# Two-layer token mixer with attention, gated recurrence, long convolution and merge

A Trainium2 kernel in Tile, and a series of changes to it. Each change is traced through the code, then its result is given.

The kernel runs two layers over 512 tokens, four token tiles of 128. In each layer it normalises the input, runs four branches (MLA, GLA, Hyena, neighbourhood attention), merges them under tanh gates and projects the result onto the residual. The weights that `piece` loads arrive on the sync queue as `raw` pieces and are split into `wh` and `wl`, so that three matmuls on the tensor engine stand for one product. PSUM is shared by `pmm`, `pa`, `pt` and `py`, eight banks in all; the scalar and vector engines read the results into SBUF pools with a fixed slot count per tag. Waits come from the traced reads and writes of each tile, and `step` inside `piece` advances queued `ada_rows` generators between the weight loads.

## The inputs

The reference program's inputs, by name, type and shape:

~~~text
x: float32 [1, 256, 1024]
c: float32 [1, 1024]
ctx: float32 [1, 256, 1024]
c_ctx: float32 [1024]
ada_w: float32 [2, 1024, 3072]
ada_b: float32 [2, 3072]
pre_g: float32 [2, 1024]
post_g: float32 [2, 1024]
w_in: float32 [2, 1024, 10688]
mla_q_norm: float32 [2, 256]
mla_w_uq: float32 [2, 256, 768]
mla_kv_norm: float32 [2, 128]
mla_w_ukv: float32 [2, 128, 1024]
na_rpb: float32 [2, 8, 15, 31]
hy_conv_w: float32 [2, 3, 1536]
hy_conv_b: float32 [2, 1536]
hy_pe_w1: float32 [2, 33, 64]
hy_pe_b1: float32 [2, 64]
hy_pe_freq: float32 [2, 2, 64]
hy_pe_w2: float32 [2, 64, 64]
hy_pe_b2: float32 [2, 64]
hy_pe_w3: float32 [2, 64, 2048]
hy_skip: float32 [2, 2, 512]
gla_wg2: float32 [2, 2, 16, 256]
gla_bg: float32 [2, 2, 256]
gla_norm: float32 [2, 128]
w_branch: float32 [2, 4, 512, 1024]
w_out: float32 [2, 1024, 1024]
~~~

## The kernel

This version passes the check below. Parts that the changes do not touch are left out, as marked.

~~~python
import math
from contextlib import ExitStack
import numpy as np
import concourse.bass as bass
import concourse.tile as tile
from concourse import mybir
F32 = mybir.dt.float32
F32R = mybir.dt.float32r
U8 = mybir.dt.uint8
AF = mybir.ActivationFunctionType
ALU = mybir.AluOpType
AX = mybir.AxisListType
P = 128
D = 1024
KT = D // P
SEQ = 256
CTX = 256
NTOK = CTX + SEQ
DEPTH = 2
GRID_W = 64
EPS = 1e-6
CHUNK = 64
IN_LAYOUT = (
# ... lines 24 to 26 left out
Z_NAMES = ("mla_z", "na_z", "hy_z", "gla_z")
def _start(name):
    a = 0
    for n, w in IN_LAYOUT:
        if n == name:
            return a
        a += w
    raise KeyError(name)
def _chunks():
    out = {"A": np.concatenate([np.arange(0, 416), np.arange(_start("gla_glr"), _start("gla_glr") + 32)])}
    for name, at in (
        [(z, _start(z)) for z in Z_NAMES]
        + [(f"na_{c}", _start("na_qkv") + 512 * i) for i, c in enumerate("qkv")]
        + [(f"hy_{c}", _start("hy_proj") + 512 * i) for i, c in enumerate(("x1", "x2", "u"))]
        + [("gla_qk", _start("gla_qk")), ("gla_v", _start("gla_v"))]
        + [(f"merge{i}", _start("merge") + 512 * i) for i in range(8)]
    ):
        out[name] = np.arange(at, at + 512)
    return out
CHUNKS = _chunks()
# ... lines 47 to 50 left out
W_TOTAL = _o
PAR = {}
# ... lines 53 to 57 left out
NPAR = _o
# ... lines 59 to 99 left out
def _layout(x, c, ctx, c_ctx, ada_w, ada_b, pre_g, post_g, w_in, mla_q_norm, mla_w_uq, mla_kv_norm, mla_w_ukv, na_rpb,
            hy_conv_w, hy_conv_b, hy_pe_w1, hy_pe_b1, hy_pe_freq, hy_pe_w2, hy_pe_b2, hy_pe_w3, hy_skip, gla_wg2, gla_bg,
            gla_norm, w_branch, w_out):
    L = DEPTH
    f32 = np.float32
    d = {}
    d["xin"] = np.concatenate([ctx[0], x[0]], axis=0).reshape(4, P, D)
    d["cc"] = np.stack([c[0].reshape(KT, P).T, c_ctx.reshape(KT, P).T], axis=2)
    d["ada_w"] = ada_w
    d["ada_b"] = np.repeat(ada_b.reshape(L, 3, 4, 256), 32, axis=2)
    d["post_g"] = post_g
    wi = []
# ... lines 112 to 118 left out
    def put(name, a):
        o, w = PAR[name]
        par[:, : a.shape[1], o : o + w] = a
    put("pre_g", pre_g.reshape(L, KT, P).transpose(0, 2, 1))
    put("q_norm", mla_q_norm.reshape(L, 2, P).transpose(0, 2, 1))
    put("kv_norm", mla_kv_norm.reshape(L, 1, P).transpose(0, 2, 1))
# ... lines 125 to 144 left out
    dcol = np.clip(jj[None, :] - jj[:, None], -15, 15) + 15
    bias = np.full((L, 8, 4, GRID_W, 4, GRID_W), f32(-1e30))
    for r in range(4):
        for rr in range(4):
            bias[:, :, r, :, rr, :] = np.where(inside, na_rpb[:, :, rr - r + 7][:, :, dcol], f32(-1e30))
    d["na_bias"] = bias.reshape(L, 8, 2, P, 256).transpose(0, 1, 3, 2, 4)
    d["w1"] = hy_pe_w1
    d["w2"] = hy_pe_w2
    d["w3"] = hy_pe_w3
    d["skip"] = hy_skip
    wg = np.zeros((L, 32, 2, 2, P), f32)
    for r in range(2):
        wg[:, 16 * r : 16 * r + 16, r] = gla_wg2[:, r].reshape(L, 16, 2, P)
    d["wg2"] = wg
    return {k: np.ascontiguousarray(v) for k, v in d.items()}
TWO_PI = 2.0 * math.pi
PI_C1 = 6.28125
PI_C2 = float(np.float32(TWO_PI - PI_C1))
PI_C3 = float(np.float32(TWO_PI - PI_C1 - PI_C2))
PI_MAX = 3.1415925
MAGIC = 12582912.0
class Block:
    def __init__(self, ctx, tc, dram, out):
        self.tc, self.nc, self.d, self.out = tc, tc.nc, dram, out
        pool = lambda name, bufs, **kw: ctx.enter_context(tc.tile_pool(name=name, bufs=bufs, **kw))
        self.const = pool("const", 1)
        self.small = pool("small", 1)
        self.hp = pool("hp", 1)
        self.mg = pool("mg", 4)
        self.raw = pool("raw", 2)
        self.wp = pool("wp", 5)
        self.gt = pool("gt", 6)
        self.gy = pool("gy", 4)
        self.s = pool("s", 19)
        self.tp = pool("tp", 16)
        self.tiny = pool("tiny", 6)
        self.dr = pool("dr", 1, space=bass.MemoryType.DRAM)
        self.pmm = pool("pmm", 2, space=bass.MemoryType.PSUM)
        self.pa = pool("pa", 3, space=bass.MemoryType.PSUM)
        self.pt = pool("pt", 2, space=bass.MemoryType.PSUM)
        self.py = pool("py", 1, space=bass.MemoryType.PSUM)
        self.n = 0
        self.queue = []
        self.ab = [self.small.tile([P, 2, 2, KT], F32, tag=f"ab{l}", name=f"ab{l}") for l in range(DEPTH)]
    def name(self, base):
        self.n += 1
        return f"{base}_{self.n}"
    def S(self, base="s", shape=(P, 512)):
        return self.s.tile(list(shape), F32, tag="s", name=self.name(base))
    def T(self, base="t", shape=(P, 512)):
        return self.tp.tile(list(shape), F32, tag="t", name=self.name(base))
    def t(self, cols, base="tiny"):
        return self.tiny.tile([P, cols], F32, tag=f"t{cols}", name=self.name(base))
    def ps(self, pool, base, shape=(P, 512)):
        return pool.tile(list(shape), F32, tag="ps", name=self.name(base))
    def mul(self, eng, out, a, b):
        eng.tensor_tensor(out=out, in0=a, in1=b, op=ALU.mult)
    def add(self, eng, out, a, b):
        eng.tensor_tensor(out=out, in0=a, in1=b, op=ALU.add)
    def sub(self, eng, out, a, b):
        eng.tensor_tensor(out=out, in0=a, in1=b, op=ALU.subtract)
    def stt(self, out, a, s, b, op0, op1):
        self.nc.vector.scalar_tensor_tensor(out=out, in0=a, scalar=s, in1=b, op0=op0, op1=op1)
    def ts(self, out, a, s1, op0, s2=None, op1=None, eng=None):
        kw = {} if op1 is None else {"op1": op1}
        (eng or self.nc.vector).tensor_scalar(out=out, in0=a, scalar1=s1, scalar2=s2, op0=op0, **kw)
    def mm(self, out, lhsT, rhs, start=True, stop=True, skip=False):
        self.nc.tensor.matmul(out, lhsT, rhs, start=start, stop=stop, skip_group_check=skip)
    def mm3(self, out, l, r, start, stop):
        self.mm(out, l[0], r[0], start=start, stop=False)
        self.mm(out, l[0], r[1], start=False, stop=False)
        self.mm(out, l[1], r[0], start=False, stop=stop)
    def tr(self, out, in_):
        self.nc.tensor.transpose(out, in_, self.ident)
    def rstd(self, ss, cols, scale=1.0):
        nc = self.nc
        m, r = self.t(cols, "ms"), self.t(cols, "rstd")
        nc.gpsimd.tensor_scalar(out=m, in0=ss, scalar1=scale, scalar2=EPS, op0=ALU.mult, op1=ALU.add)
        nc.gpsimd.tensor_tensor(out=r, in0=m, in1=self.mhalf[:, :cols], op=ALU.pow)
        return r
    def split(self, hi, lo, src, lo_eng=None):
        self.nc.scalar.copy(hi, src)
        self.sub(lo_eng or self.nc.vector, lo, src, hi.bitcast(F32))
    def piece(self, src, n):
        nc = self.nc
        raw = self.raw.tile([P, 2, 512], F32, tag="raw", name=self.name("raw"))
        nc.sync.dma_start(raw[:, :, :n], src.rearrange("(p k n) -> p k n", p=P, k=2))
        hi = self.wp.tile([P, 2, 512], F32R, tag="wh", name=self.name("wh"))
        lo = self.wp.tile([P, 2, 512], F32R, tag="wl", name=self.name("wl"))
        nc.scalar.copy(hi[:, :, :n], raw[:, :, :n])
        self.sub(nc.vector, lo[:, :, :n], raw[:, :, :n], hi.bitcast(F32)[:, :, :n])
        self.step()
        return hi, lo
    def chunk(self, l, name):
        n = len(CHUNKS[name])
        size = P * 2 * n
        o = CH_OFF[name]
        return [self.piece(self.d["w_in"][l, o + i * size : o + (i + 1) * size], n) for i in range(4)]
    def hT(self, s, kt, a, b):
        hi, lo = self.h[s]
        return hi[:, kt, a:b], lo[:, kt, a:b]
    def w(self, ws, kt, a, b):
        hi, lo = ws[kt // 2]
        return hi[:, kt % 2, a:b], lo[:, kt % 2, a:b]
    def proj_tok(self, ws, tt, a=0, b=512):
        ps = self.ps(self.pmm, "pj")
        for kt in range(KT):
            self.mm3(ps[:, a:b], self.hT(tt // 2, kt, (tt % 2) * P, (tt % 2 + 1) * P), self.w(ws, kt, a, b), kt == 0, kt == KT - 1)
        return ps
    def proj_chan(self, ws, ct, streams):
        ps = self.ps(self.pmm, "pc")
        for s in streams:
            for kt in range(KT):
                self.mm3(ps[:, s * 256 : s * 256 + 256], self.w(ws, kt, ct * P, ct * P + P), self.hT(s, kt, 0, 256), kt == 0, kt == KT - 1)
        return ps
    def setup(self):
        nc, d = self.nc, self.d
        C = self.const
        self.ident = C.tile([P, P], F32, tag="ident", name="ident")
        nc.sync.dma_start(self.ident, d["ident"])
        cc = C.tile([P, KT, 2], F32, tag="cc", name="cc")
        nc.sync.dma_start(cc, d["cc"])
        self.par = []
        for l in range(DEPTH):
            p = C.tile([P, NPAR], F32, tag=f"par{l}", name=f"par{l}")
            nc.scalar.dma_start(p, d["par"][l])
            self.par.append(p)
        self.mhalf = C.tile([P, 16], F32, tag="mhalf", name="mhalf")
        nc.gpsimd.memset(self.mhalf, -0.5)
        self.ones = C.tile([P, P], F32, tag="ones", name="ones")
        nc.gpsimd.memset(self.ones, 1.0)
        self.sv = C.tile([P, KT, 32], F32, tag="sv", name="sv")
        nc.gpsimd.memset(self.sv, 0.0)
        th = C.tile([P, KT, 2], F32, tag="th", name="th")
        nc.scalar.activation(th, cc, AF.Tanh, scale=0.5)
        self.ts(th, th, 0.5, ALU.mult, 0.5, ALU.add)
        self.mul(nc.vector, self.sv[:, :, 0:2], th, cc)
        self.dft = C.tile([P, 8, P], F32, tag="dft", name="dft")
        nc.scalar.dma_start(self.dft, d["dft"])
        self.scan_mask = C.tile([P, NTOK], F32, tag="scan_mask", name="scan_mask")
        nc.scalar.dma_start(self.scan_mask, d["scan_mask"])
        self.causal = C.tile([P, 2, P], U8, tag="causal", name="causal")
        nc.scalar.dma_start(self.causal, d["causal"])
        self.kr_tab = C.tile([P, 4, 2, 32], F32, tag="kr_tab", name="kr_tab")
        nc.scalar.dma_start(self.kr_tab, d["kr_tab"])
        self.filt = [self.dr.tile([2, 4, P, 512], F32, tag=f"filt{l}", name=f"filt{l}") for l in range(DEPTH)]
        self.gate = [self.dr.tile([2, D], F32, tag=f"gate{l}", name=f"gate{l}") for l in range(DEPTH)]
        self.xres = self.dr.tile([4, P, D], F32, tag="xres", name="xres")
    def pp(self, l, name, i=0, rows=P):
        o, _ = PAR[name]
        return self.par[l][:rows, o + i : o + i + 1]
    def ada_rows(self, l, part, wide=False):
        nc, d = self.nc, self.d
        rows = self.small.tile([P, 256], F32, tag="rows", name=self.name("rows"))
        nc.gpsimd.dma_start(rows, d["ada_b"][l, part])
        for kt in range(KT):
            pool, tag = ((self.wp, "wh"), (self.wp, "wl"), (self.raw, "raw"))[kt % 3] if wide else (self.raw, "raw")
            raw = pool.tile([P, D], F32, tag=tag, name=self.name("adaw"))
            nc.sync.dma_start(raw, d["ada_w"][l, kt * P : (kt + 1) * P, part * D : (part + 1) * D])
            ps = self.ps(self.pa, "ada")
            for j in range(4):
                self.mm(ps[32 * j : 32 * j + 32, 0:256], self.sv[:, kt, :], raw[:, j * 256 : j * 256 + 256])
            self.add(nc.vector, rows, rows, ps[:, 0:256])
            if kt < KT - 1:
                yield
        if part == 2:
            for v in range(2):
                for j in range(4):
                    nc.gpsimd.dma_start(self.gate[l][v, j * 256 : j * 256 + 256], rows[32 * j + v : 32 * j + v + 1, :])
            yield
            return
        ps = self.ps(self.pt, "adat")
        for b in range(2):
            self.tr(ps[:, b * P : b * P + P], rows[:, b * P : b * P + P])
        view = ps[:, 0:256].rearrange("p (b j w) -> p j b w", b=2, j=4)
        for v in range(2):
            dst = self.ab[l][:, v, part, :].rearrange("p (j b) -> p j b", j=4)
            src = view[:, :, :, v]
            if part == 0:
                nc.vector.tensor_copy(dst, src)
            else:
                o, w = PAR["pre_g"]
                pre = self.par[l][:, o : o + w].rearrange("p (j b) -> p j b", j=4)
                self.stt(dst, src, 1.0, pre, ALU.add, ALU.mult)
        yield
    def later(self, *gens):
        self.queue = [*self.queue, *gens]
    def step(self):
        while self.queue:
            try:
                next(self.queue[0])
                return
            except StopIteration:
                self.queue.pop(0)
    def gates(self, l, streams):
        nc, d = self.nc, self.d
        out = {s: [] for s in streams}
        for half in range(2):
# ... lines 343 to 345 left out
            for s in streams:
                g = self.S("gate")
                nc.gpsimd.dma_start(g, self.gate[l][1 - s : 2 - s, sl].to_broadcast([P, 512]))
                self.mul(nc.gpsimd, g, g, pg)
                out[s].append(g)
        return out
    def norm_in(self, s, xt, ab):
        nc = self.nc
        v = 1 - s
        hi = self.hp.tile([P, KT, 256], F32R, tag=f"hh{s}", name=self.name("hh"))
        lo = self.hp.tile([P, KT, 256], F32R, tag=f"hl{s}", name=self.name("hl"))
        xn = []
        for i in range(2):
            ss = self.t(1, "ss")
            a = [self.T("xn"), self.T("xn")]
            ss2 = self.t(2, "ss2")
            for j in range(2):
                nc.scalar.activation(a[j], xt[i][:, j * 512 : j * 512 + 512], AF.Square, accum_out=ss2[:, j : j + 1])
            self.add(nc.vector, ss, ss2[:, 0:1], ss2[:, 1:2])
            r = self.rstd(ss, 1, 1.0 / D)
            for j in range(2):
                self.ts(a[j], xt[i][:, j * 512 : j * 512 + 512], r, ALU.mult)
            xn.append(a)
        for q in range(4):
            ps = self.ps(self.pt, "ht", (P, 2, 256))
            for kk in range(2):
                kt = 2 * q + kk
                for i in range(2):
                    self.tr(ps[:, kk, i * P : i * P + P], xn[i][kt // 4][:, (kt % 4) * P : (kt % 4) * P + P])
            h32 = self.T("h32", (P, 2, 256))
            for kk in range(2):
                kt = 2 * q + kk
                self.ts(h32[:, kk, :], ps[:, kk, :], ab[:, v, 1, kt : kt + 1], ALU.mult, ab[:, v, 0, kt : kt + 1], ALU.add)
            self.split(hi[:, 2 * q : 2 * q + 2, :], lo[:, 2 * q : 2 * q + 2, :], h32)
        return hi, lo
    def sin_of(self, ps, l, bn, fn):
        nc = self.nc
        arg, k, r = (self.S("arg"), self.S("argk"), self.S("argr"))
        arg, k, r = arg[:64, 0:256], k[:64, 0:256], r[:64, 0:256]
        self.ts(arg, ps, self.pp(l, bn, 0, 64), ALU.add, self.pp(l, fn, 0, 64), ALU.mult)
        self.ts(k, arg, 1.0 / TWO_PI, ALU.mult, MAGIC, ALU.add)
        self.ts(k, k, MAGIC, ALU.subtract)
        self.stt(r, k, -PI_C1, arg, ALU.mult, ALU.add)
        self.stt(arg, k, -PI_C2, r, ALU.mult, ALU.add)
        self.stt(r, k, -PI_C3, arg, ALU.mult, ALU.add)
        self.ts(r, r, PI_MAX, ALU.min, -PI_MAX, ALU.max)
        nc.scalar.activation(arg, r, AF.Sin)
        return arg
    def filter_mlp(self, l):
        nc, d = self.nc, self.d
        pos = self.S("pos")
        nc.gpsimd.dma_start(pos[:33, 0:256], d["pos"])
        w = self.S("w12")
        nc.gpsimd.dma_start(w[:33, 0:64], d["w1"][l])
        nc.gpsimd.dma_start(w[:64, 64:128], d["w2"][l])
        ps = self.ps(self.pa, "f1")
        self.mm(ps[:64, 0:256], w[:33, 0:64], pos[:33, 0:256])
        a1 = self.sin_of(ps[:64, 0:256], l, "b1", "f1")
        ps = self.ps(self.pa, "f2")
        self.mm(ps[:64, 0:256], w[:64, 64:128], a1)
        a2 = self.sin_of(ps[:64, 0:256], l, "b2", "f2")
        return a2
    def filters(self, l):
        nc, d = self.nc, self.d
        a2 = self.filter_mlp(l)
        a2v = a2.rearrange("p (j e) -> p e j", e=2)
        win = [self.S("win"), self.S("win")]
        nc.gpsimd.dma_start(win[0], d["window"][0])
        nc.gpsimd.dma_start(win[1], d["window"][1])
        for n in range(2):
            f = {}
            for dr in range(2):
                w3 = self.S("w3")
                col = (n * 2 + dr) * 512
                nc.gpsimd.dma_start(w3[:64, :], d["w3"][l, :, col : col + 512])
                for e in range(2):
                    ps = self.ps(self.pa, "f3")
                    self.mm(ps, a2v[:, e, :], w3[:64, :])
                    f[dr, e] = self.S("filt")
                    self.mul(nc.vector, f[dr, e], ps, win[e])
            tot = self.ps(self.pt, "fsum")
            for i, key in enumerate(f):
                ab = self.S("fabs")
                nc.scalar.activation(ab, f[key], AF.Abs)
                self.mm(tot, self.ones, ab, i == 0, i == 3)
            rn = self.S("rn")
            self.ts(rn, tot, EPS, ALU.add)
            nc.vector.reciprocal(rn, rn)
            skip = self.S("skip")
            nc.gpsimd.dma_start(skip[:1, :], d["skip"][l, n : n + 1, :])
            nc.vector.memset(f[1, 0][:1, :], 0.0)
            for e in range(2):
                for dr in range(2):
                    self.mul(nc.vector, f[dr, e], f[dr, e], rn)
                if e == 0:
                    self.add(nc.vector, f[0, 0][:1, :], f[0, 0][:1, :], skip[:1, :])
                sm = self.S("fsm")
                self.add(nc.vector, sm, f[0, e], f[1, e])
                self.sub(nc.vector, f[0, e], f[0, e], f[1, e])
                f[1, e] = sm
            for im in range(2):
                src = (lambda e: f[1, e]) if im == 0 else (lambda e: f[0, e])
                po = self.ps(self.pa, "ho")
                self.mm(po, self.dft[:, 2 + im, :], src(1))
                pe = self.ps(self.pa, "he")
                self.mm(pe, self.dft[:, im, :], src(0))
                ho = self.S("ho")
                nc.scalar.copy(ho, po)
                a, b = self.S("ha"), self.S("hb")
                self.add(nc.vector, a, pe, ho)
                self.sub(nc.vector, b, pe, ho)
                nc.gpsimd.dma_start(self.filt[l][n, im], a)
                nc.gpsimd.dma_start(self.filt[l][n, 2 + im], b)
    def zgate(self, l, name, outs):
        nc = self.nc
        ws = self.chunk(l, name)
        g = []
        lo = outs[0] * 256
        for ct in range(4):
            ps = self.proj_chan(ws, ct, outs)
            t, z = self.S("zt"), self.S("zg")
            nc.scalar.activation(t[:, lo:], ps[:, lo:], AF.Tanh, scale=0.5)
            self.stt(z[:, lo:], t[:, lo:], 1.0, ps[:, lo:], ALU.add, ALU.mult)
            g.append(z)
        return g
    def ytiles(self):
        return (
            [self.gy.tile([P, 512], F32R, tag="gh", name=self.name("gh")) for _ in range(4)],
            [self.gy.tile([P, 512], F32R, tag="gl", name=self.name("gl")) for _ in range(4)],
        )
    def softmax(self, ps, nk, pt_out):
# ... lines 477 to 479 left out
        p = self.T("p")
        nc.scalar.activation(p[:, :nk], ps[:, :nk], AF.Exp, bias=mx, scale=1.0, accum_out=sm)
        nc.vector.reciprocal(rs, sm)
        self.ts(p[:, :nk], p[:, :nk], rs, ALU.mult)
# ... lines 484 to 487 left out
        for b in range(0, nb, 2):
            nc.scalar.copy(pt_out[b // 2], pt[:, b : b + 2, :])
    def attention(self, outs, qk, v, bias, ys, g, ct):
        nc = self.nc
        for s in outs:
# ... lines 493 to 495 left out
            for h in range(2):
                pt = [self.T("pt", (P, 2, 256)) for _ in range(nb // 2)]
                for i in range(2):
                    ps = self.ps(self.pa, "sc")
                    q, k = qk(h, s * 256 + i * P, nk)
                    self.mm(ps[:, :nk], q, k)
                    if s == 1 and bias is not None:
                        self.add(nc.vector, ps[:, 256:512], ps[:, 256:512], bias[h][:, i, :])
                    self.softmax(ps, nk, [t[:, :, i * P : i * P + P] for t in pt])
                pts.append(pt)
            py = self.ps(self.py, "y")
            for b in range(nb):
                for h in range(2):
                    self.mm(py[64 * h : 64 * h + 64, 0:256], v[b][:, ct * P + 64 * h : ct * P + 64 * h + 64], pts[h][b // 2][:, b % 2, :],
                            b == 0, b == nb - 1)
            self.gated(ys, g, ct, py[:, 0:256], slice(s * 256, s * 256 + 256))
    def gated(self, ys, g, ct, src, sl):
        nc = self.nc
        y = self.T("y32")
        self.mul(nc.vector, y[:, sl], src, g[ct][:, sl])
        self.split(ys[0][ct][:, sl], ys[1][ct][:, sl], y[:, sl], nc.gpsimd)
    def mla_latents(self, l, outs):
        nc = self.nc
        ws = self.chunk(l, "A")
        full = 0 in outs
        self.cqT = [self.S("cqT"), self.S("cqT")]
        self.ckvT, self.rotT = self.S("ckvT"), self.S("rotT")
        self.glrT = self.S("glrT")
        xts = []
        pg = self.ps(self.pa, "glrp")
        for s in (0, 1):
            pts = {b: self.ps(self.pt if b < 2 else self.pa if b == 2 else self.py, "lat") for b in ((0, 1, 2, 3) if s in outs else (2, 3))}
            for i in range(2):
                tt = 2 * s + i
                c0 = 0 if s in outs else 256
                ps = self.proj_tok(ws, tt, c0, 448)
                xt = self.T("xt")
                ss = self.t(2, "lss")
                nc.gpsimd.memset(ss, 1.0)
                junk = self.T("junk")
                if s in outs:
                    nc.scalar.activation(junk[:, 0:256], ps[:, 0:256], AF.Square, scale=1.0 / 16, accum_out=ss[:, 0:1])
                nc.scalar.activation(junk[:, 256:384], ps[:, 256:384], AF.Square, scale=128 ** -0.5, accum_out=ss[:, 1:2])
                r = self.rstd(ss, 2)
                if s in outs:
                    self.ts(xt[:, 0:256], ps[:, 0:256], r[:, 0:1], ALU.mult)
                self.ts(xt[:, 256:384], ps[:, 256:384], r[:, 1:2], ALU.mult)
                kr = self.T("kr")
                nc.vector.tensor_copy(kr[:, 0:64], ps[:, 384:448])
                if s == 1:
                    v4 = lambda a: a.rearrange("p (h s e) -> p h s e", h=2, s=2)
                    self.mul(nc.gpsimd, kr[:, 64:96], kr[:, 0:32], self.kr_tab[:, tt, 0, :])
                    self.mul(nc.gpsimd, v4(kr[:, 96:128]), v4(kr[:, 0:32])[:, :, ::-1, :], v4(self.kr_tab[:, tt, 1, :]))
                    self.add(nc.gpsimd, kr[:, 0:32], kr[:, 64:96], kr[:, 96:128])
                nc.gpsimd.tensor_copy(xt[:, 384:512].rearrange("p (r e) -> p r e", r=4), kr[:, 0:32].unsqueeze(1).to_broadcast([P, 4, 32]))
                for b in pts:
                    self.tr(pts[b][:, i * P : i * P + P], xt[:, b * P : b * P + P])
                self.tr(pg[:32, tt * P : tt * P + P], kr[:, 32:64])
            sl = slice(s * 256, s * 256 + 256)
            for b, p in pts.items():
                if b < 2:
                    self.ts(self.cqT[b][:, sl], p[:, 0:256], self.pp(l, "q_norm", b), ALU.mult)
                elif b == 2:
                    self.ts(self.ckvT[:, sl], p[:, 0:256], self.pp(l, "kv_norm"), ALU.mult)
                else:
                    nc.scalar.copy(self.rotT[:, sl], p[:, 0:256])
        nc.scalar.copy(self.glrT[:32, :], pg[:32, :])
    def mla(self, l, outs, g, ys):
# ... lines 564 to 569 left out
        for tt in range(4):
            ps = self.ps(self.pa, "mv")
            self.mm(ps, self.ckvT[:, tt * P : tt * P + P], wk[1])
            nc.scalar.copy(v[tt], ps)
        tab = [self.S("qtab"), self.S("qtab")]
# ... lines 575 to 579 left out
        for ct in range(4):
            ps = self.ps(self.pa, "kn")
            self.mm(ps, wk[0][:, ct * P : ct * P + P], self.ckvT)
            nc.scalar.copy(ks[0][0:64, :], ps[0:64, :])
            nc.vector.tensor_copy(ks[1][64:128, :], ps[64:128, :])
# ... lines 585 to 587 left out
            for h in range(2):
                ps = self.ps(self.pa, "q")
                for b in range(2):
                    self.mm(ps[:, lo:], wq[:, b, h * P : h * P + P], self.cqT[b][:, lo:], b == 0, b == 1)
                q = self.T("q")
                self.mul(nc.vector, q[:, lo:], ps[:, lo:], tab[h][:, lo:])
                qs.append(q)
            self.attention(outs, lambda h, t0, nk: (qs[h][:, t0 : t0 + P], ks[h][:, 0:nk]), v, None, ys, g, ct)
    def na(self, l, outs, g, ys):
# ... lines 597 to 614 left out
        for ct in range(4):
            ps = self.proj_chan(wk, ct, (0, 1))
            k = self.S("nk")
            nc.scalar.copy(k, ps)
            bias = []
            for h in range(2):
                b = self.T("nab", (P, 2, 256))
                nc.gpsimd.dma_start(b, d["na_bias"][l, 2 * ct + h])
                bias.append(b)
            self.attention(outs, lambda h, t0, nk: (qs[ct][h][:, t0 : t0 + P], k[:, 0:nk]), v, bias, ys, g, ct)
    def short_conv(self, l, which, ps, ct, outs, keep=False):
        nc = self.nc
        lo = outs[0] * 256
        i = which * 4 + ct
        y = (self.S if keep else self.T)("cv")
        nc.scalar.activation(y[:, lo:], ps[:, lo:], AF.Identity, scale=self.pp(l, "conv_w", 12 + i), bias=self.pp(l, "conv_b", i))
        pv = ps[:, lo:].rearrange("p (s t) -> p s t", t=256)
        yv = y[:, lo:].rearrange("p (s t) -> p s t", t=256)
        self.stt(yv[:, :, 1:256], pv[:, :, 0:255], self.pp(l, "conv_w", i), yv[:, :, 1:256], ALU.mult, ALU.add)
        self.stt(yv[:, :, 0:255], pv[:, :, 1:256], self.pp(l, "conv_w", 24 + i), yv[:, :, 0:255], ALU.mult, ALU.add)
        return y
# ... lines 636 to 649 left out
    def hyena(self, l, outs, g, ys):
# ... lines 651 to 660 left out
        for n in range(2):
            H = []
# ... lines 663 to 666 left out
            for s in outs:
                ua, ub = [], []
                for im in range(2):
                    po = self.ps(self.pa, "uo")
                    self.mm(po, self.dft[:, 2 + im, :], u[2 * s + 1])
                    pe = self.ps(self.pa, "ue")
                    self.mm(pe, self.dft[:, im, :], u[2 * s])
                    uo = self.T("uo")
                    nc.scalar.copy(uo, po)
# ... lines 676 to 699 left out
                if n == 0:
                    for e in range(2):
                        ps = self.ps(self.pa, "yv")
                        self.mm(ps, self.dft[:, 4 + 2 * e, :], pq[e][0], True, False)
                        self.mm(ps, self.dft[:, 5 + 2 * e, :], pq[e][1], False, True)
                        self.mul(nc.vector, u[2 * s + e], ps, x1[2 * s + e])
                else:
                    sl = slice(s * 256, s * 256 + 256)
                    for ct in range(4):
                        ps = self.ps(self.pt, "yc")
                        for e in range(2):
                            for im in range(2):
                                self.mm(ps[:, e * P : e * P + P], pq[e][im][:, ct * P : ct * P + P], self.dft[:, 4 + 2 * e + im, :],
                                        im == 0, im == 1)
                        y = self.T("y32")
# ... lines 715 to 736 left out
    def gla_gates(self, l):
# ... lines 738 to 741 left out
        for p in range(2):
            for r in range(2):
                ps = self.ps(self.pa, "lg")
                self.mm(ps, wg[:32, r, p, :], self.glrT[:32, :])
                mn, mx = self.S("mn"), self.T("ee")
                bg = self.pp(l, "bg", 2 * r + p)
# ... lines 748 to 752 left out
        for k, e in es.items():
            nc.scalar.activation(e, e, AF.Ln, bias=1.0)
            self.sub(nc.gpsimd, la[k], la[k], e)
        return la
    def gla_core(self, l, outs, qkv, la):
        q, k, v = qkv
        o = {tt: self.S("glao") for tt in range(2 * outs[0], 4)}
        for p in range(2):
            for r in range(2):
                self.gla_dir(p, r, outs, la[p, r], q[p], k[p], v, o)
        return o
# ... lines 764 to 782 left out
    def gla_dir(self, p, r, outs, la, q, k, v, o):
# ... lines 784 to 817 left out
        nc.scalar.copy(kT, ps)
        kv = [self.ps(self.pa, "kv0"), self.ps(self.pa, "kv1")]
        for c in order[:-1]:
            rows = slice(64 * (c % 2), 64 * (c % 2) + 64)
            for h in range(2):
                self.mm(kv[c % 2][64 * h : 64 * h + 64, (c // 2) * P : (c // 2) * P + P], kT[rows, c // 2, h * 64 : h * 64 + 64],
                        v[c // 2][rows, (2 * p + h) * P : (2 * p + h) * P + P])
        st = {}
        u = None
# ... lines 827 to 841 left out
        for s in outs:
            at = self.T("at", (P, 2, 2, P))
            nc.gpsimd.memset(at, 0.0)
            ps = self.ps(self.pa, "atp", (P, 2, 2, P))
            for i in range(2):
                tt = 2 * s + i
                for h in range(2):
                    self.mm(ps[:, i, h, :], kt_[:, tt * P : tt * P + P], qp[h][:, tt * P : tt * P + P])
            nc.vector.copy_predicated(at.rearrange("p i h t -> p (i h) t"), self.causal[:, r, :].unsqueeze(1).to_broadcast([P, 4, P]),
                                      ps.rearrange("p i h t -> p (i h) t"))
            po = self.ps(self.py, "go", (P, 2, 2, P))
            for i in range(2):
                tt = 2 * s + i
                for h in range(2):
                    self.mm(po[:, i, h, :], at[:, i, h, :], v[tt][:, (2 * p + h) * P : (2 * p + h) * P + P], i == 0 and h == 0, False, skip=True)
            for i in range(2):
                tt = 2 * s + i
                for cc in range(2):
                    c = 2 * tt + cc
                    if c not in st:
                        continue
                    for h in range(2):
                        self.mm(po[64 * cc : 64 * cc + 64, i, h, :], qp[h][:, c * CHUNK : c * CHUNK + CHUNK], st[c], False, True, skip=True)
            for i in range(2):
                dst = o[2 * s + i][:, 2 * p * P : 2 * p * P + 2 * P]
                src = po[:, i].rearrange("p h t -> p (h t)")
                if r == 0:
                    nc.scalar.copy(dst, src)
                else:
                    self.add(nc.vector, dst, dst, src)
    def merge_gates(self, l, i, half, outs):
        ws = self.chunk(l, f"merge{2 * i + half}")
        gates = {}
        for tt in (2 * s + j for s in outs for j in range(2)):
            ps = self.proj_tok(ws, tt)
            gates[tt] = self.gt.tile([P, 512], F32, tag="gt", name=self.name("gt"))
            self.nc.scalar.activation(gates[tt], ps, AF.Tanh, scale=0.5)
        return gates
    def merge(self, l, i, half, gates, ys, merged):
        nc, d = self.nc, self.d
        wb = [self.piece(d["w_branch"][l, i, half, j].rearrange("p k n -> (p k n)"), 512) for j in range(2)]
        for tt in gates:
            ps = self.ps(self.pa, "br")
            for kt in range(4):
                sl = slice(tt * P, tt * P + P)
                self.mm3(ps, (ys[0][kt][:, sl], ys[1][kt][:, sl]), self.w(wb, kt, 0, 512), kt == 0, kt == 3)
            dst = merged[tt][:, half * 512 : half * 512 + 512]
            if self.first:
                self.stt(dst, gates[tt], 1.0, ps, ALU.add, ALU.mult)
            else:
                self.stt(gates[tt], gates[tt], 1.0, ps, ALU.add, ALU.mult)
                self.add(nc.gpsimd, dst, dst, gates[tt])
    def merge_all(self, l, i, outs, ys, merged):
        g = [self.merge_gates(l, i, half, outs) for half in range(2)]
        for half in range(2):
            self.merge(l, i, half, g[half], ys, merged)
        self.first = False
    def project_out(self, l, outs, merged):
        nc, d = self.nc, self.d
        mT = {}
        for s in outs:
            hi = self.hp.tile([P, KT, 256], F32R, tag=f"hh{s}", name=self.name("mh"))
            lo = self.hp.tile([P, KT, 256], F32R, tag=f"hl{s}", name=self.name("ml"))
            for i in range(2):
                for q in range(2):
                    ps = self.ps(self.pt, "mt", (P, 4, P))
                    for kk in range(4):
                        kt = 4 * q + kk
                        self.tr(ps[:, kk, :], merged[2 * s + i][:, kt * P : kt * P + P])
                    hv, lv = hi[:, 4 * q : 4 * q + 4, i * P : i * P + P], lo[:, 4 * q : 4 * q + 4, i * P : i * P + P]
                    nc.scalar.activation(hv, ps, AF.Copy, scale=0.25)
                    self.stt(lv, ps, 0.25, hv.bitcast(F32), ALU.mult, ALU.subtract)
            mT[s] = (hi, lo)
        tts = [2 * s + j for s in outs for j in range(2)]
        o = {tt: self.mg.tile([P, D], F32, tag="mg", name=self.name("o")) for tt in tts}
        ss = {tt: self.t(2, "pss") for tt in tts}
        for half in range(2):
            wo = [self.piece(d["w_out"][l, half, j].rearrange("p k n -> (p k n)"), 512) for j in range(4)]
            for tt in tts:
                ps = self.ps(self.pa, "wo")
                hi, lo = mT[tt // 2]
                sl = slice((tt % 2) * P, (tt % 2) * P + P)
                for kt in range(KT):
                    self.mm3(ps, (hi[:, kt, sl], lo[:, kt, sl]), self.w(wo, kt, 0, 512), kt == 0, kt == KT - 1)
                junk = self.T("junk")
                nc.scalar.activation(junk, ps, AF.Square, accum_out=ss[tt][:, half : half + 1])
                nc.vector.tensor_copy(o[tt][:, half * 512 : half * 512 + 512], ps)
        return o, ss
    def residual(self, l, tt, o, ss, gate):
        nc, d = self.nc, self.d
        s1 = self.t(1, "ss")
        self.add(nc.vector, s1, ss[:, 0:1], ss[:, 1:2])
        r = self.rstd(s1, 1, 1.0 / D)
        for half in range(2):
            sl = slice(half * 512, half * 512 + 512)
            x = self.T("x")
            nc.gpsimd.dma_start(x, (d["xin"] if l == 0 else self.xres)[tt][:, sl])
            self.stt(o[:, sl], o[:, sl], r, gate[half], ALU.mult, ALU.mult)
            self.add(nc.gpsimd, o[:, sl], o[:, sl], x)
        return o
    def run(self):
        nc, d = self.nc, self.d
        self.setup()
        xt = []
        for tt in range(4):
            t = self.mg.tile([P, D], F32, tag="mg", name=self.name("x0"))
            nc.scalar.dma_start(t, d["xin"][tt])
            xt.append(t)
        self.filters(0)
        for part in range(2):
            for _ in self.ada_rows(0, part, True):
                pass
        for l in range(DEPTH):
            outs = (0, 1) if l < DEPTH - 1 else (1,)
            self.h = [self.norm_in(s, xt[2 * s : 2 * s + 2], self.ab[l]) for s in range(2)]
            self.mla_latents(l, outs)
            if l == 1:
                self.filters(1)
            merged = {}
            self.first = True
            gz = self.zgate(l, "mla_z", outs)
            ys = self.ytiles()
            self.mla(l, outs, gz, ys)
            qkv = self.gla_in(l, outs)
            for s in outs:
                for j in range(2):
                    merged[2 * s + j] = self.mg.tile([P, D], F32, tag="mg", name=self.name("merged"))
            la = self.gla_gates(l)
            self.merge_all(l, 0, outs, ys, merged)
            o = self.gla_core(l, outs, qkv, la)
            gz = self.zgate(l, "gla_z", outs)
            ys = self.ytiles()
            self.gla_finish(l, outs, o, gz, ys)
            if l == 0:
                self.later(*(self.ada_rows(ll, part) for ll, part in ((0, 2), (1, 0), (1, 1), (1, 2))))
            self.merge_all(l, 3, outs, ys, merged)
            gz = self.zgate(l, "hy_z", outs)
            ys = self.ytiles()
            self.hyena(l, outs, gz, ys)
            self.merge_all(l, 2, outs, ys, merged)
            gz = self.zgate(l, "na_z", outs)
            ys = self.ytiles()
            self.na(l, outs, gz, ys)
            self.merge_all(l, 1, outs, ys, merged)
            gate = self.gates(l, outs)
            o, ss = self.project_out(l, outs, merged)
            xt = []
            if l + 1 < DEPTH:
                assert not self.queue
            for s in outs:
                for j in range(2):
                    tt = 2 * s + j
                    x = self.residual(l, tt, o[tt], ss[tt], gate[s])
                    if l == DEPTH - 1:
                        nc.sync.dma_start(self.out[j], x)
                    elif s == 1:
                        nc.gpsimd.dma_start(self.xres[tt], x)
                    xt.append(x)
def build(tc, dram, out):
    with ExitStack() as ctx:
        Block(ctx, tc, dram, out).run()
def kernel(**inputs):
    import concourse.bacc as bacc
    from concourse.bass_utils import run_bass_kernel_spmd
    nc = bacc.Bacc("TRN2", target_bir_lowering=False, num_devices=1)
    arrays = {f"in_{k}": v for k, v in {**_layout(**{k: np.asarray(v) for k, v in inputs.items()}), **_constants()}.items()}
    aps = {k[3:]: nc.dram_tensor(k, v.shape, mybir.dt.from_np(v.dtype), kind="ExternalInput").ap() for k, v in arrays.items()}
    out = nc.dram_tensor("out_0", (2, P, D), F32, kind="ExternalOutput").ap()
    with tile.TileContext(nc) as tc:
        build(tc, aps, out)
    r = run_bass_kernel_spmd(nc, [arrays], core_ids=[0])
    return r.results[0]["out_0"].reshape(1, SEQ, D)
~~~

## The check

Each version is built for the chip and then run in the instruction-level simulator with its race detector on. The run must end, and the outputs must be finite and agree with the reference within bounds. A version can fail by a data race (a PSUM bank conflict among them), a semaphore race, a deadlock, NaN or inf, wrong values, a read of memory that it has not written, or a refusal by the build. The simulator fills memory that was never written with NaN and refuses most reads of bytes that still belong to an earlier tile. Tile gives a tile its slot at its first write; tiles of one tag take their slots in the order in which the code first writes them, while other ready work may be reordered; a deadlock over slots is found when the kernel is built.

## Change 1, to the kernel above

~~~diff
--- before.py
+++ after.py
@@ -417,7 +417,7 @@
             for dr in range(2):
                 w3 = self.S("w3")
                 col = (n * 2 + dr) * 512
-                nc.gpsimd.dma_start(w3[:64, :], d["w3"][l, :, col : col + 512])
+                nc.scalar.dma_start(w3[:64, :], d["w3"][l, :, col : col + 512])
                 for e in range(2):
                     ps = self.ps(self.pa, "f3")
                     self.mm(ps, a2v[:, e, :], w3[:64, :])
@@ -432,7 +432,7 @@
             self.ts(rn, tot, EPS, ALU.add)
             nc.vector.reciprocal(rn, rn)
             skip = self.S("skip")
-            nc.gpsimd.dma_start(skip[:1, :], d["skip"][l, n : n + 1, :])
+            nc.scalar.dma_start(skip[:1, :], d["skip"][l, n : n + 1, :])
             nc.vector.memset(f[1, 0][:1, :], 0.0)
             for e in range(2):
                 for dr in range(2):
~~~

The change issues the loads of `w3` and `skip` in `filters` from the scalar queue instead of the gpsimd queue. Two things are to be checked: whether each `s` slot that `w3` or `skip` waits for is freed without any work queued behind that load on the scalar engine, and whether the reads of `w3[:64, :]` and `skip[:1, :]` wait for their loads to land.

A `filters` call takes its `S` tiles in this order: eight in `filter_mlp`, two `win`, twice one `w3` with two `filt`, four `fabs`, `rn`, then `skip`. In layer 0 the first two `w3` are the 11th and 14th of 19 slots and wait for nothing. `skip` is the 22nd and needs three releases. Seven `filter_mlp` tiles and both `w3` have their last reader above it. Open at `skip` are `a2`, two `win`, four `filt`, `rn` and itself, nine; `cqT`, `ckvT`, `rotT` and `glrT` make 14 in layer 1. For `n` = 1 the earlier `ho`, `a` and `b` are read by vector and gpsimd lines above. Every release comes from lines above the load, none from scalar work behind it.

`self.mm(ps, a2v[:, e, :], w3[:64, :])` and the `add` of `skip[:1, :]` read the rows that the loads write. These reads are traced on the tile, so each waits for its load whatever queue issues it. The Trainium skill's page "DMA: Bandwidth & Descriptors" says that the full count of 16 means all data landed.

Verdict: it passes the check.

Result: the version passed the check.

## Change 2, to the kernel above

~~~diff
--- before.py
+++ after.py
@@ -179,8 +179,8 @@
         self.tp = pool("tp", 16)
         self.tiny = pool("tiny", 6)
         self.dr = pool("dr", 1, space=bass.MemoryType.DRAM)
-        self.pmm = pool("pmm", 2, space=bass.MemoryType.PSUM)
-        self.pa = pool("pa", 3, space=bass.MemoryType.PSUM)
+        self.pmm = pool("pmm", 3, space=bass.MemoryType.PSUM)
+        self.pa = pool("pa", 2, space=bass.MemoryType.PSUM)
         self.pt = pool("pt", 2, space=bass.MemoryType.PSUM)
         self.py = pool("py", 1, space=bass.MemoryType.PSUM)
         self.n = 0
@@ -295,22 +295,22 @@
         return self.par[l][:rows, o + i : o + i + 1]
     def ada_rows(self, l, part, wide=False):
         nc, d = self.nc, self.d
-        rows = self.small.tile([P, 256], F32, tag="rows", name=self.name("rows"))
-        nc.gpsimd.dma_start(rows, d["ada_b"][l, part])
+        ps = self.ps(self.pmm, "ada")
         for kt in range(KT):
             pool, tag = ((self.wp, "wh"), (self.wp, "wl"), (self.raw, "raw"))[kt % 3] if wide else (self.raw, "raw")
             raw = pool.tile([P, D], F32, tag=tag, name=self.name("adaw"))
             nc.sync.dma_start(raw, d["ada_w"][l, kt * P : (kt + 1) * P, part * D : (part + 1) * D])
-            ps = self.ps(self.pa, "ada")
             for j in range(4):
-                self.mm(ps[32 * j : 32 * j + 32, 0:256], self.sv[:, kt, :], raw[:, j * 256 : j * 256 + 256])
-            self.add(nc.vector, rows, rows, ps[:, 0:256])
+                self.mm(ps[32 * j : 32 * j + 32, 0:256], self.sv[:, kt, :], raw[:, j * 256 : j * 256 + 256], kt == 0, kt == KT - 1)
             if kt < KT - 1:
                 yield
+        rows, bias = self.T("rows"), self.T("adab")
+        nc.gpsimd.dma_start(bias[:, 0:256], d["ada_b"][l, part])
+        self.add(nc.vector, rows[:, 0:256], ps[:, 0:256], bias[:, 0:256])
         if part == 2:
             for v in range(2):
                 for j in range(4):
-                    nc.gpsimd.dma_start(self.gate[l][v, j * 256 : j * 256 + 256], rows[32 * j + v : 32 * j + v + 1, :])
+                    nc.gpsimd.dma_start(self.gate[l][v, j * 256 : j * 256 + 256], rows[32 * j + v : 32 * j + v + 1, 0:256])
             yield
             return
         ps = self.ps(self.pt, "adat")
@@ -404,10 +404,11 @@
         ps = self.ps(self.pa, "f2")
         self.mm(ps[:64, 0:256], w[:64, 64:128], a1)
         a2 = self.sin_of(ps[:64, 0:256], l, "b2", "f2")
-        return a2
-    def filters(self, l):
-        nc, d = self.nc, self.d
-        a2 = self.filter_mlp(l)
+        keep = self.const.tile([64, 256], F32, tag=f"a2_{l}", name=f"a2_{l}")
+        nc.vector.tensor_copy(keep, a2)
+        return keep
+    def filters(self, l, a2):
+        nc, d = self.nc, self.d
         a2v = a2.rearrange("p (j e) -> p e j", e=2)
         win = [self.S("win"), self.S("win")]
         nc.gpsimd.dma_start(win[0], d["window"][0])
@@ -881,7 +882,7 @@
         nc, d = self.nc, self.d
         wb = [self.piece(d["w_branch"][l, i, half, j].rearrange("p k n -> (p k n)"), 512) for j in range(2)]
         for tt in gates:
-            ps = self.ps(self.pa, "br")
+            ps = self.ps(self.pmm, "br")
             for kt in range(4):
                 sl = slice(tt * P, tt * P + P)
                 self.mm3(ps, (ys[0][kt][:, sl], ys[1][kt][:, sl]), self.w(wb, kt, 0, 512), kt == 0, kt == 3)
@@ -918,7 +919,7 @@
         for half in range(2):
             wo = [self.piece(d["w_out"][l, half, j].rearrange("p k n -> (p k n)"), 512) for j in range(4)]
             for tt in tts:
-                ps = self.ps(self.pa, "wo")
+                ps = self.ps(self.pmm, "wo")
                 hi, lo = mT[tt // 2]
                 sl = slice((tt % 2) * P, (tt % 2) * P + P)
                 for kt in range(KT):
@@ -942,12 +943,13 @@
     def run(self):
         nc, d = self.nc, self.d
         self.setup()
+        a2 = [self.filter_mlp(l) for l in range(DEPTH)]
         xt = []
         for tt in range(4):
             t = self.mg.tile([P, D], F32, tag="mg", name=self.name("x0"))
             nc.scalar.dma_start(t, d["xin"][tt])
             xt.append(t)
-        self.filters(0)
+        self.filters(0, a2[0])
         for part in range(2):
             for _ in self.ada_rows(0, part, True):
                 pass
@@ -956,7 +958,7 @@
             self.h = [self.norm_in(s, xt[2 * s : 2 * s + 2], self.ab[l]) for s in range(2)]
             self.mla_latents(l, outs)
             if l == 1:
-                self.filters(1)
+                self.filters(1, a2[1])
             merged = {}
             self.first = True
             gz = self.zgate(l, "mla_z", outs)
~~~

The change accumulates `ada_rows` in one `pmm` tile across its yields, moves `br` and `wo` to `pmm`, resizes `pmm` and `pa`, and computes both `filter_mlp` results early into `const`. Two things are to be checked: whether two `pa` slots cover all tiles open together, as in `mla_latents` and `gla_dir`, and whether the open `ada` tile keeps its sums while other `pmm` tiles come and go.

`mla_latents` opens `pg` with one `lat` in `pa`, and `gla_dir` opens `kv0` with `kv1`; two slots cover each pair. The `ada` tile has its own bank, and its matmuls write one 32-partition quadrant each. By the Trainium skill's PSUM page a first matmul clears only its bank and quadrants, so the sums stand.

But `ada` keeps one of three `pmm` slots for eight steps. In `merge_all(l, 3, outs, ys, merged)` of layer 0, the `merge_gates` calls spend eight steps and finish the first generator. They need eight `gt` tiles against six slots, so the last two `pj` stay open until `merge` frees half 0's gates. Its first `piece` opens the next `ada`: three of three. `br`, whose reader the release of the gates waits for, now needs a fourth.

`ada` cannot close. Four `w_branch` pieces and the first `hy_z` piece fill the five `wh` slots, unread. The second and third `hy_z` pieces then hold both `raw` slots, so `kt` = 6 gets none. `br` waits for `ada`, `ada` for `raw`, `raw` for `wh`, `wh` for `br`.

Verdict: it deadlocks.

Result: the version deadlocked.

~~~text
DeadlockException: Deadlock detected!
Tile gt_818_3630 (needed by I-3631, InstActivation from kernel.py::879) is waiting for a slot of tag 'gt' of pool 'gt' (bufs=6); all of that tag's slots are held by gt_788_3408, gt_790_3435, gt_792_3462, gt_794_3489, gt_814_3576, gt_816_3603.
Tile br_830_3684 (needed by I-3685, InstMatmult from kernel.py::212) is waiting for a slot of tag 'ps' of pool 'pmm' (bufs=3); all of that tag's slots are held by ada_824_3665, pj_817_3605, pj_819_3632.
Tile wh_851_3842 (needed by I-3844, InstTensorCopy from kernel.py::234) is waiting for a slot of tag 'wh' of pool 'wp' (bufs=5); all of that tag's slots are held by wh_822_3661, wh_827_3674, wh_835_3746, wh_839_3758, wh_847_3830.
[cut]
~~~

## Change 3, to the kernel above

~~~diff
--- before.py
+++ after.py
@@ -168,7 +168,7 @@
         self.tc, self.nc, self.d, self.out = tc, tc.nc, dram, out
         pool = lambda name, bufs, **kw: ctx.enter_context(tc.tile_pool(name=name, bufs=bufs, **kw))
         self.const = pool("const", 1)
-        self.small = pool("small", 1)
+        self.small = pool("small", 2)
         self.hp = pool("hp", 1)
         self.mg = pool("mg", 4)
         self.raw = pool("raw", 2)
@@ -179,8 +179,8 @@
         self.tp = pool("tp", 16)
         self.tiny = pool("tiny", 6)
         self.dr = pool("dr", 1, space=bass.MemoryType.DRAM)
-        self.pmm = pool("pmm", 2, space=bass.MemoryType.PSUM)
-        self.pa = pool("pa", 3, space=bass.MemoryType.PSUM)
+        self.pmm = pool("pmm", 3, space=bass.MemoryType.PSUM)
+        self.pa = pool("pa", 2, space=bass.MemoryType.PSUM)
         self.pt = pool("pt", 2, space=bass.MemoryType.PSUM)
         self.py = pool("py", 1, space=bass.MemoryType.PSUM)
         self.n = 0
~~~

The change gives pool `small` two buffers per tag instead of one, and moves one PSUM buffer from `pa` to `pmm`. Two things are to be checked: whether the second copies of `ab0`, `ab1` and `rows` fit in SBUF beside the other pools, and whether no point of the kernel needs more than two `pa` tiles open at once, `pg` with `lat` and `kv0` with `kv1` included.

`ab0` and `ab1` are 128 bytes per partition each and `rows` is 1,024, so two buffers make `small` 2,560 bytes. `hp`, `mg`, `raw`, `wp`, `gt`, `gy`, `s` and `tp` come to 198,656, and `const` without `par` to 9,664: 210,880 in all. The Trainium skill's page "SBUF — State Buffer" gives about 208 KiB usable, about 212,800 bytes, which leaves about 1,900. The printed parameter indices reach 67 columns, 536 bytes for both `par` tables, and `tiny` holds six slots of one or two columns per printed tag. On the printed lines the copies fit.

`ada` opens and closes in `pa` within one step. `filters` and `hyena` each open `po` and `pe`; `mla_latents` opens `pg` and one `lat`, which `self.ts(self.ckvT[:, sl]` reads before the next stream's. `gla_dir` opens `kv0` and `kv1`, and `po` there is in `py`. None passes two.

In `merge_all` two `pj` wait for `gt` in `pmm`, but `br` takes `pa`, and its `stt` reads it at once, so the gates return.

Verdict: it passes the check.

Result: the version passed the check.

## Change 4, to the kernel above

~~~diff
--- before.py
+++ after.py
@@ -918,7 +918,7 @@
         for half in range(2):
             wo = [self.piece(d["w_out"][l, half, j].rearrange("p k n -> (p k n)"), 512) for j in range(4)]
             for tt in tts:
-                ps = self.ps(self.pa, "wo")
+                ps = self.ps(self.pmm, "wo")
                 hi, lo = mT[tt // 2]
                 sl = slice((tt % 2) * P, (tt % 2) * P + P)
                 for kt in range(KT):
@@ -942,6 +942,7 @@
     def run(self):
         nc, d = self.nc, self.d
         self.setup()
+        a2 = [self.filter_mlp(l) for l in range(DEPTH)]
         xt = []
         for tt in range(4):
             t = self.mg.tile([P, D], F32, tag="mg", name=self.name("x0"))
~~~

The change takes the `wo` accumulators in `project_out` from `pmm` instead of `pa`, and calls `filter_mlp` for both layers after `setup`, with the result `a2` left unused in `run`. Two things are to be checked: whether the `s` slots behind the unread `a2` tiles come free for the later `S` tiles, and whether each `wo` tile gets a `pmm` slot whose earlier readers have finished.

`filter_mlp` takes eight `S` tiles: `pos`, `w12`, and three in each `sin_of`. Two calls take 16 of 19 slots, and `filters(0)` starts with eight more, so its fourth tile is the first to wait. The returned tile is `arg`, whose last access is the write by `nc.scalar.activation(arg, r, AF.Sin)`. A slot is released after its tile's last traced access, and a Python list is no access. The other seven tiles of each call are last read inside that call. All 16 come free through lines above `filters(0)`.

A `wo` tile is 2,048 bytes per partition, one bank. Its 24 matmuls are followed by two readers, `AF.Square` and `nc.vector.tensor_copy` into `o[tt]`. In layer 0 the `mg` slot for `o[tt]` comes from `merged`, last read by `self.tr` before any `wo`; in layer 1 two `merged` and two `o` tiles fit the four slots together. Neither reader needs a later `pmm` tile. The `pj` tiles ahead close through `Tanh`, whose `gt` slots return through `br` in `pa`. With two slots, the third `wo` waits for the release of the first, which follows both its readers.

Verdict: it passes the check.

Result: the version passed the check.

## Change 5, on top of change 4

~~~diff
--- before.py
+++ after.py
@@ -179,8 +179,8 @@
         self.tp = pool("tp", 16)
         self.tiny = pool("tiny", 6)
         self.dr = pool("dr", 1, space=bass.MemoryType.DRAM)
-        self.pmm = pool("pmm", 2, space=bass.MemoryType.PSUM)
-        self.pa = pool("pa", 3, space=bass.MemoryType.PSUM)
+        self.pmm = pool("pmm", 3, space=bass.MemoryType.PSUM)
+        self.pa = pool("pa", 2, space=bass.MemoryType.PSUM)
         self.pt = pool("pt", 2, space=bass.MemoryType.PSUM)
         self.py = pool("py", 1, space=bass.MemoryType.PSUM)
         self.n = 0
@@ -295,22 +295,22 @@
         return self.par[l][:rows, o + i : o + i + 1]
     def ada_rows(self, l, part, wide=False):
         nc, d = self.nc, self.d
-        rows = self.small.tile([P, 256], F32, tag="rows", name=self.name("rows"))
-        nc.gpsimd.dma_start(rows, d["ada_b"][l, part])
+        ps = self.ps(self.pmm, "ada")
         for kt in range(KT):
             pool, tag = ((self.wp, "wh"), (self.wp, "wl"), (self.raw, "raw"))[kt % 3] if wide else (self.raw, "raw")
             raw = pool.tile([P, D], F32, tag=tag, name=self.name("adaw"))
             nc.sync.dma_start(raw, d["ada_w"][l, kt * P : (kt + 1) * P, part * D : (part + 1) * D])
-            ps = self.ps(self.pa, "ada")
             for j in range(4):
-                self.mm(ps[32 * j : 32 * j + 32, 0:256], self.sv[:, kt, :], raw[:, j * 256 : j * 256 + 256])
-            self.add(nc.vector, rows, rows, ps[:, 0:256])
+                self.mm(ps[32 * j : 32 * j + 32, 0:256], self.sv[:, kt, :], raw[:, j * 256 : j * 256 + 256], kt == 0, kt == KT - 1)
             if kt < KT - 1:
                 yield
+        rows, bias = self.T("rows"), self.T("adab")
+        nc.gpsimd.dma_start(bias[:, 0:256], d["ada_b"][l, part])
+        self.add(nc.vector, rows[:, 0:256], ps[:, 0:256], bias[:, 0:256])
         if part == 2:
             for v in range(2):
                 for j in range(4):
-                    nc.gpsimd.dma_start(self.gate[l][v, j * 256 : j * 256 + 256], rows[32 * j + v : 32 * j + v + 1, :])
+                    nc.gpsimd.dma_start(self.gate[l][v, j * 256 : j * 256 + 256], rows[32 * j + v : 32 * j + v + 1, 0:256])
             yield
             return
         ps = self.ps(self.pt, "adat")
@@ -404,10 +404,11 @@
         ps = self.ps(self.pa, "f2")
         self.mm(ps[:64, 0:256], w[:64, 64:128], a1)
         a2 = self.sin_of(ps[:64, 0:256], l, "b2", "f2")
-        return a2
-    def filters(self, l):
-        nc, d = self.nc, self.d
-        a2 = self.filter_mlp(l)
+        keep = self.const.tile([64, 256], F32, tag=f"a2_{l}", name=f"a2_{l}")
+        nc.vector.tensor_copy(keep, a2)
+        return keep
+    def filters(self, l, a2):
+        nc, d = self.nc, self.d
         a2v = a2.rearrange("p (j e) -> p e j", e=2)
         win = [self.S("win"), self.S("win")]
         nc.gpsimd.dma_start(win[0], d["window"][0])
@@ -948,7 +949,7 @@
             t = self.mg.tile([P, D], F32, tag="mg", name=self.name("x0"))
             nc.scalar.dma_start(t, d["xin"][tt])
             xt.append(t)
-        self.filters(0)
+        self.filters(0, a2[0])
         for part in range(2):
             for _ in self.ada_rows(0, part, True):
                 pass
@@ -957,7 +958,7 @@
             self.h = [self.norm_in(s, xt[2 * s : 2 * s + 2], self.ab[l]) for s in range(2)]
             self.mla_latents(l, outs)
             if l == 1:
-                self.filters(1)
+                self.filters(1, a2[1])
             merged = {}
             self.first = True
             gz = self.zgate(l, "mla_z", outs)
~~~

The change accumulates `ada_rows` in a `pmm` tile across yields, takes `rows` and `adab` from `tp`, resizes `pmm` and `pa`, and passes `filters` an `a2` kept in `const`. Two things are to be checked: whether `pmm` and `tp` always have slots for the interleaved `ada_rows` and its callers, and whether two `pa` slots cover every set of tiles open together, as in `mla_latents` and `gla_dir`.

`step` advances only `self.queue[0]`, and `self.add(nc.vector, rows[:, 0:256], ps[:, 0:256], bias[:, 0:256])` stands in the same `next` as the last matmul, so at most one `ada` is open. The callers hold most in `merge_all`: eight gates against six `gt` slots leave two `pj` waiting. That is three of three `pmm` slots. Half 0's gates are freed by the `stt` on `br` and the `add` after it, and `br` is in `pa`, so it runs, the gates return and both `pj` close. Meanwhile `adaw` is read by matmuls into the open `ada`, so `raw` returns as well. `pc` closes by `Tanh` and `stt` in `zgate` and by `AF.Identity` and `stt` in `short_conv`, `wo` by `AF.Square` and a copy.

`rows` and `adab` are opened and last read within that `next`: two of 16 `tp` slots. `merge_gates`, `merge` and `zgate` hold no `T` tile across `piece`.

`ada` has left `pa`. `mla_latents` opens `pg` and one `lat` there, `gla_dir` opens `kv0` and `kv1`, `filters` and `hyena` each open `po` and `pe`, `merge` one `br` at a time. Each set is at most two.

Verdict: it passes the check.

Result: the version passed the check.
